# Layer-1 weight low halves and SSM tables prepared during the layer-0 FFN and staged in DRAM

A Trainium2 kernel in Tile, reviewed for correctness before it was run.

## The reference

~~~python
import math
import jax, jax.numpy as jnp
from jax import lax
import numpy as np
D_MODEL = 2048
BATCH = 1
SEQ = 256
DEPTH = 2
DEC_BATCH = 8
DEC_SEQ = 1
PAST_LEN = 2048
PAGE_SIZE = 128
MIX_WIDTH = D_MODEL
ATTN_WIDTH = MIX_WIDTH // 2
SSM_WIDTH = MIX_WIDTH - ATTN_WIDTH
HEAD_DIM = 64
N_HEADS = ATTN_WIDTH // HEAD_DIM
N_KV_HEADS = max(1, N_HEADS // 8)
KV_REP = N_HEADS // N_KV_HEADS
WINDOW = 128
ROPE_THETA = 10000.0
SSM_GROUP = 16
SSM_GROUPS = SSM_WIDTH // SSM_GROUP
SSM_STATE = 64
D_FF = ((8 * D_MODEL // 3 + 255) // 256) * 256
CONV_W = 3
RMS_EPS = 1e-6
KV_COLS = N_KV_HEADS * HEAD_DIM
IN_COLS = ATTN_WIDTH + 2 * KV_COLS + SSM_WIDTH
NEG_INF = -1e30
kernel_name = "hymba_swa_s5_convffn_decode_step"
def rmsnorm(x, g):
    xf = x.astype(jnp.float32)
    y = xf * lax.rsqrt(jnp.mean(xf * xf, axis=-1, keepdims=True) + RMS_EPS)
    return (y * g.astype(jnp.float32)).astype(x.dtype)
def rope(x, pos):
    half = HEAD_DIM // 2
    inv = ROPE_THETA ** (-jnp.arange(half, dtype=jnp.float32) / half)
    ang = pos.astype(jnp.float32)[:, None] * inv[None, :]
    cos = jnp.cos(ang)[None, :, None, :]
    sin = jnp.sin(ang)[None, :, None, :]
    xf = x.astype(jnp.float32)
    x1, x2 = xf[..., :half], xf[..., half:]
    out = jnp.concatenate([x1 * cos - x2 * sin, x2 * cos + x1 * sin], axis=-1)
    return out.astype(x.dtype)
def sink_attention(q, k, v, mask, sinks):
    s = jnp.einsum("...qhrd,...khd->...hrqk", q.astype(jnp.float32), k.astype(jnp.float32)) * (HEAD_DIM ** -0.5)
    s = jnp.where(mask, s, NEG_INF)
    sink = sinks.astype(jnp.float32).reshape(N_KV_HEADS, KV_REP, 1, 1)
    m = jnp.maximum(jnp.max(s, axis=-1, keepdims=True), sink)
    p = jnp.exp(s - m)
    denom = jnp.sum(p, axis=-1, keepdims=True) + jnp.exp(sink - m)
    o = jnp.einsum("...hrqk,...khd->...qhrd", p / denom, v.astype(jnp.float32))
    return o.astype(q.dtype)
def attn_prompt(q, k, v, sinks):
    B, L = q.shape[:2]
    nb = L // WINDOW
    qb = q.reshape(B, nb, WINDOW, N_KV_HEADS, KV_REP, HEAD_DIM)
    def band(t):
        tb = t.reshape(B, nb, WINDOW, N_KV_HEADS, HEAD_DIM)
        prev = jnp.concatenate([jnp.zeros_like(tb[:, :1]), tb[:, :-1]], axis=1)
        return jnp.concatenate([prev, tb], axis=2)
    qi = jnp.arange(WINDOW)[:, None]
    kj = jnp.arange(2 * WINDOW)[None, :]
    diff = qi + WINDOW - kj
    blk = jnp.arange(nb)[:, None, None]
    valid = (diff >= 0) & (diff <= WINDOW) & (blk * WINDOW - WINDOW + kj >= 0)
    mask = valid[None, :, None, None]
    o = sink_attention(qb, band(k), band(v), mask, sinks)
    return o.reshape(B, L, ATTN_WIDTH)
def attn_sample(q, k, v, buf_k, buf_v, sinks):
    DB, S = q.shape[:2]
    WB = buf_k.shape[1]
    keys = jnp.concatenate([buf_k.astype(k.dtype), k], axis=1)
    vals = jnp.concatenate([buf_v.astype(v.dtype), v], axis=1)
    t = PAST_LEN + jnp.arange(S)
    spos = jnp.concatenate([PAST_LEN - WB + jnp.arange(WB), PAST_LEN + jnp.arange(S)])
    diff = t[:, None] - spos[None, :]
    mask = ((diff >= 0) & (diff <= WINDOW))[None, None, None]
    o = sink_attention(q.reshape(DB, S, N_KV_HEADS, KV_REP, HEAD_DIM), keys, vals, mask, sinks)
    return o.reshape(DB, S, ATTN_WIDTH), keys[:, -WB:], vals[:, -WB:]
def cmul(ar, ai, br, bi):
    return ar * br - ai * bi, ar * bi + ai * br
def s5_mixer(u, a_re, a_im, b_re, b_im, c_re, c_im, d, log_dt, w_glu, b_glu, h0=None):
    f32 = jnp.float32
    Bt, L = u.shape[:2]
    uf = u.astype(f32).reshape(Bt, L, SSM_GROUPS, SSM_GROUP)
    dt = jnp.exp(log_dt.astype(f32))[:, None]
    ar, ai = a_re.astype(f32), a_im.astype(f32)
    mag = jnp.exp(ar * dt)
    lr, li = mag * jnp.cos(ai * dt), mag * jnp.sin(ai * dt)
    nr, ni = lr - 1.0, li
    den = ar * ar + ai * ai
    qr = (nr * ar + ni * ai) / den
    qi = (ni * ar - nr * ai) / den
    bbr, bbi = cmul(qr[..., None], qi[..., None], b_re.astype(f32), b_im.astype(f32))
    xr = jnp.einsum("blgc,gpc->blgp", uf, bbr)
    xi = jnp.einsum("blgc,gpc->blgp", uf, bbi)
    if h0 is not None:
        pr, pi_ = cmul(lr, li, h0[0].astype(f32), h0[1].astype(f32))
        xr = xr.at[:, 0].add(pr)
        xi = xi.at[:, 0].add(pi_)
    a_r = jnp.broadcast_to(lr, (1, L) + lr.shape)
    a_i = jnp.broadcast_to(li, (1, L) + li.shape)
    def combine(e1, e2):
        a1r, a1i, b1r, b1i = e1
        a2r, a2i, b2r, b2i = e2
        nar, nai = cmul(a2r, a2i, a1r, a1i)
        nbr, nbi = cmul(a2r, a2i, b1r, b1i)
        return nar, nai, nbr + b2r, nbi + b2i
    _, _, hr, hi = lax.associative_scan(combine, (a_r, a_i, xr, xi), axis=1)
    y = (jnp.einsum("blgp,gcp->blgc", hr, c_re.astype(f32))
         - jnp.einsum("blgp,gcp->blgc", hi, c_im.astype(f32))
         + d.astype(f32).reshape(SSM_GROUPS, SSM_GROUP) * uf)
    z = jax.nn.gelu(y.reshape(Bt, L, SSM_WIDTH)).astype(u.dtype)
    out = z * jax.nn.sigmoid(z @ w_glu + b_glu)
    return out, hr[:, -1], hi[:, -1]
def conv_ffn(h, w_up, conv_w, conv_b, w_down, buf=None):
    up = h @ w_up
    Bt, L = up.shape[:2]
    if buf is None:
        pad = jnp.zeros((Bt, CONV_W - 1, up.shape[-1]), up.dtype)
    else:
        pad = buf.astype(up.dtype)
    ext = jnp.concatenate([pad, up], axis=1)
    conv = conv_b
    for j in range(CONV_W):
        conv = conv + conv_w[j] * ext[:, j:j + L]
    g, val = jnp.split(conv, 2, axis=-1)
    out = (jax.nn.silu(g) * val) @ w_down
    return out, ext[:, -(CONV_W - 1):]
def trunk_layer(x, pos, p, l, cache=None):
    Bt, L = x.shape[:2]
    h = rmsnorm(x, p["attn_norm_g"][l])
    proj = h @ p["w_in"][l]
    q, k, v, u = jnp.split(proj, [ATTN_WIDTH, ATTN_WIDTH + KV_COLS, ATTN_WIDTH + 2 * KV_COLS], axis=-1)
    q = rope(q.reshape(Bt, L, N_HEADS, HEAD_DIM), pos)
    k = rope(k.reshape(Bt, L, N_KV_HEADS, HEAD_DIM), pos)
    v = v.reshape(Bt, L, N_KV_HEADS, HEAD_DIM)
    sinks = p["attn_sinks"][l]
    if cache is None:
        a = attn_prompt(q, k, v, sinks)
        wb = min(WINDOW, L)
        nk, nv = k[:, -wb:], v[:, -wb:]
        h0, cbuf = None, None
    else:
        buf_k, buf_v, h0r, h0i, cbuf = cache
        a, nk, nv = attn_sample(q, k, v, buf_k, buf_v, sinks)
        h0 = (h0r, h0i)
    s, hr, hi = s5_mixer(u, p["ssm_a_re"][l], p["ssm_a_im"][l], p["ssm_b_re"][l], p["ssm_b_im"][l],
                         p["ssm_c_re"][l], p["ssm_c_im"][l], p["ssm_d"][l], p["ssm_log_dt"][l],
                         p["w_glu"][l], p["b_glu"][l], h0)
    mix = jnp.concatenate([rmsnorm(a, p["attn_out_norm_g"][l]), rmsnorm(s, p["ssm_out_norm_g"][l])], axis=-1)
    x = x + mix @ p["w_out"][l]
    f, nconv = conv_ffn(rmsnorm(x, p["ffn_norm_g"][l]), p["w_up"][l], p["conv_w"][l], p["conv_b"][l],
                        p["w_down"][l], cbuf)
    x = x + f
    return x, (nk, nv, hr, hi, nconv)
def setup_inputs(seed: int = 0) -> dict:
    key = jax.random.key(seed)
    ks = jax.random.split(key, 32)
    f32 = jnp.float32
    def nrm(k, shape, scale):
        return jax.random.normal(k, shape, f32) * scale
    w_buf = min(WINDOW, PAST_LEN)
    n = jnp.arange(SSM_STATE, dtype=f32)
    G, P = SSM_GROUPS, SSM_STATE
    return {
        "x_prompt": nrm(ks[0], (BATCH, SEQ, D_MODEL), 1.0),
        "x_sample": nrm(ks[1], (DEC_BATCH, DEC_SEQ, D_MODEL), 1.0),
        "cache_k": nrm(ks[2], (DEPTH, DEC_BATCH, w_buf, N_KV_HEADS, HEAD_DIM), 1.0),
        "cache_v": nrm(ks[3], (DEPTH, DEC_BATCH, w_buf, N_KV_HEADS, HEAD_DIM), 1.0),
        "state_ssm_re": nrm(ks[4], (DEPTH, DEC_BATCH, G, P), 0.5),
        "state_ssm_im": nrm(ks[5], (DEPTH, DEC_BATCH, G, P), 0.5),
        "state_conv": nrm(ks[6], (DEPTH, DEC_BATCH, CONV_W - 1, 2 * D_FF), 1.0),
        "attn_norm_g": 1.0 + nrm(ks[7], (DEPTH, D_MODEL), 0.02),
        "w_in": nrm(ks[8], (DEPTH, D_MODEL, IN_COLS), D_MODEL ** -0.5),
        "attn_sinks": nrm(ks[9], (DEPTH, N_HEADS), 0.5),
        "ssm_a_re": -0.5 + nrm(ks[10], (DEPTH, G, P), 0.01),
        "ssm_a_im": math.pi * n + nrm(ks[11], (DEPTH, G, P), 0.01),
        "ssm_b_re": nrm(ks[12], (DEPTH, G, P, SSM_GROUP), (2 * SSM_GROUP) ** -0.5),
        "ssm_b_im": nrm(ks[13], (DEPTH, G, P, SSM_GROUP), (2 * SSM_GROUP) ** -0.5),
        "ssm_c_re": nrm(ks[14], (DEPTH, G, SSM_GROUP, P), (2 * P) ** -0.5),
        "ssm_c_im": nrm(ks[15], (DEPTH, G, SSM_GROUP, P), (2 * P) ** -0.5),
        "ssm_d": nrm(ks[16], (DEPTH, SSM_WIDTH), 0.5),
        "ssm_log_dt": jax.random.uniform(ks[17], (DEPTH, G), f32, math.log(1e-3), math.log(1e-1)),
        "w_glu": nrm(ks[18], (DEPTH, SSM_WIDTH, SSM_WIDTH), SSM_WIDTH ** -0.5),
        "b_glu": nrm(ks[19], (DEPTH, SSM_WIDTH), 0.01),
        "attn_out_norm_g": 1.0 + nrm(ks[20], (DEPTH, ATTN_WIDTH), 0.02),
        "ssm_out_norm_g": 1.0 + nrm(ks[21], (DEPTH, SSM_WIDTH), 0.02),
        "w_out": nrm(ks[22], (DEPTH, MIX_WIDTH, D_MODEL), MIX_WIDTH ** -0.5),
        "ffn_norm_g": 1.0 + nrm(ks[23], (DEPTH, D_MODEL), 0.02),
        "w_up": nrm(ks[24], (DEPTH, D_MODEL, 2 * D_FF), D_MODEL ** -0.5),
        "conv_w": nrm(ks[25], (DEPTH, CONV_W, 2 * D_FF), CONV_W ** -0.5),
        "conv_b": nrm(ks[26], (DEPTH, 2 * D_FF), 0.01),
        "w_down": nrm(ks[27], (DEPTH, D_FF, D_MODEL), D_FF ** -0.5),
        "final_norm_g": 1.0 + nrm(ks[28], (D_MODEL,), 0.02),
    }
def reference(x_prompt, x_sample, cache_k, cache_v, state_ssm_re, state_ssm_im, state_conv,
              attn_norm_g, w_in, attn_sinks, ssm_a_re, ssm_a_im, ssm_b_re, ssm_b_im, ssm_c_re, ssm_c_im,
              ssm_d, ssm_log_dt, w_glu, b_glu, attn_out_norm_g, ssm_out_norm_g, w_out, ffn_norm_g,
              w_up, conv_w, conv_b, w_down, final_norm_g):
    p = dict(attn_norm_g=attn_norm_g, w_in=w_in, attn_sinks=attn_sinks, ssm_a_re=ssm_a_re, ssm_a_im=ssm_a_im,
             ssm_b_re=ssm_b_re, ssm_b_im=ssm_b_im, ssm_c_re=ssm_c_re, ssm_c_im=ssm_c_im, ssm_d=ssm_d,
             ssm_log_dt=ssm_log_dt, w_glu=w_glu, b_glu=b_glu, attn_out_norm_g=attn_out_norm_g,
             ssm_out_norm_g=ssm_out_norm_g, w_out=w_out, ffn_norm_g=ffn_norm_g, w_up=w_up,
             conv_w=conv_w, conv_b=conv_b, w_down=w_down)
    pos_p = jnp.arange(x_prompt.shape[1], dtype=jnp.int32)
    pos_s = PAST_LEN + jnp.arange(x_sample.shape[1], dtype=jnp.int32)
    xp, xs = x_prompt, x_sample
    st_p = []
    st_s = []
    for l in range(DEPTH):
        xp, sp = trunk_layer(xp, pos_p, p, l)
        xs, ss = trunk_layer(xs, pos_s, p, l,
                             (cache_k[l], cache_v[l], state_ssm_re[l], state_ssm_im[l], state_conv[l]))
        st_p.append(sp)
        st_s.append(ss)
    y_prompt = rmsnorm(xp, final_norm_g)
    y_sample = rmsnorm(xs, final_norm_g)
    k_prompt = jnp.stack([s[0] for s in st_p], 0)
    v_prompt = jnp.stack([s[1] for s in st_p], 0)
    ssm_re_prompt = jnp.stack([s[2] for s in st_p], 0)
    ssm_im_prompt = jnp.stack([s[3] for s in st_p], 0)
    conv_prompt = jnp.stack([s[4] for s in st_p], 0)
    k_sample = jnp.stack([s[0] for s in st_s], 0)
    v_sample = jnp.stack([s[1] for s in st_s], 0)
    ssm_re_sample = jnp.stack([s[2] for s in st_s], 0)
    ssm_im_sample = jnp.stack([s[3] for s in st_s], 0)
    conv_sample = jnp.stack([s[4] for s in st_s], 0)
    return (y_prompt, y_sample, k_prompt, v_prompt, ssm_re_prompt, ssm_im_prompt, conv_prompt,
            k_sample, v_sample, ssm_re_sample, ssm_im_sample, conv_sample)
_first_inputs = setup_inputs
def setup_inputs(seed=0):
    import zlib
    import numpy as np
    out = dict(_first_inputs(seed))
    spreads = {}
    factors = {'attn_sinks': 2.758,
     'ssm_a_re': 14.921,
     'b_glu': 8.0,
     'attn_out_norm_g': 12.048,
     'ssm_out_norm_g': 12.258,
     'conv_b': 20.494,
     'final_norm_g': 7.395,
     'ffn_norm_g': 2.763}
    for name, (base, spread) in spreads.items():
        noise = np.random.default_rng([zlib.crc32(name.encode()), seed]).standard_normal(out[name].shape)
        drawn = base * np.exp(spread * noise) if base else spread * noise
        out[name] = __import__('jax').numpy.asarray(drawn.astype(out[name].dtype))
    for name, factor in factors.items():
        out[name] = (out[name] * factor).astype(out[name].dtype)
    return out
_narrow_inputs = setup_inputs
def setup_inputs(seed=0):
    out = dict(_narrow_inputs(seed))
    wider = {'ssm_a_re': 4.4, 'attn_out_norm_g': 3.31, 'ssm_out_norm_g': 3.31, 'final_norm_g': 3.06}
    for name, times in wider.items():
        mean = out[name].mean()
        out[name] = (mean + times * (out[name] - mean)).astype(out[name].dtype)
    return out
_drawn_inputs = setup_inputs
def setup_inputs(seed=0):
    import zlib
    import numpy as np
    out = dict(_drawn_inputs(seed))
    spreads = {}
    factors = {}
    for name, (base, spread) in spreads.items():
        noise = np.random.default_rng([zlib.crc32(name.encode()), seed]).standard_normal(out[name].shape)
        drawn = base * np.exp(spread * noise) if base else spread * noise
        out[name] = __import__('jax').numpy.asarray(drawn.astype(out[name].dtype))
    for name, factor in factors.items():
        out[name] = (out[name] * factor).astype(out[name].dtype)
    return out
~~~

## The kernel before

This version passed the check below.

Parts that the change does not touch are left out, as marked.

~~~python
import math
from contextlib import ExitStack
import numpy as np
import concourse.bass as bass
import concourse.tile as tile
from concourse import mybir
from concourse._compat import with_exitstack
F32 = mybir.dt.float32
F32R = mybir.dt.float32r
I32 = mybir.dt.int32
AF = mybir.ActivationFunctionType
ALU = mybir.AluOpType
AX = mybir.AxisListType
PSUM = bass.MemoryType.PSUM
P = 128
NPR = 256
NS = 8
NT = NPR + NS
DEPTH = 2
D = 2048
DK = D // P
DFF = 5632
FK = DFF // P
PAST = 2048
NCH = 32
HC = NPR // 2
EPS = 1e-6
NEG = -1e30
UNIT = 4
PARTS = ((0, 16), (16, 16), (32, 12))
ORDERS = (("k q0 u0 u1 v q1 q2 q3 u2 q4 q5 q6 u3 q7 u4 u5 u6 u7 oa0 oa1 oa2 oa3 oa4 oa5 oa6 oa7 oa8 oa9 oa10 "
          "oa11 oa12 oa13 glu0 glu1 glu2 glu3 glu4 glu5 glu6 glu7 oa14 oa15 os0 os1 os2 os3 os4 os5 os6 os7 os8 "
          "os9 os10 os11 os12 os13 os14 os15").split(),
          ("k q0 v u0 u1 q1 q2 q3 q4 q5 u2 u3 q6 q7 u4 u5 u6 u7 oa0 oa1 oa2 oa3 oa4 oa5 oa6 oa7 oa8 oa9 oa10 "
          "oa11 oa12 glu0 oa13 glu1 glu2 glu3 glu4 glu5 glu6 glu7 oa14 oa15 os0 os1 os2 os3 os4 os5 os6 os7 os8 "
          "os9 os10 os11 os12 os13 os14 os15").split())
NUNITS = DEPTH * 2720 // UNIT
PLAIN = 18 * DK // UNIT
PLAINS = (0,)
def plain(i):
    return i // (NUNITS // DEPTH) in PLAINS and i % (NUNITS // DEPTH) < PLAIN
class Engine:
    SETS = {AF.Exp: "e", AF.Sin: "s", AF.Gelu_apprx_tanh: "g", AF.Tanh: "g", AF.Silu: "i", AF.Sqrt: "q"}
    def __init__(self, plan, key, eng):
        self.plan, self.key, self.eng = plan, key, eng
    def cost(self, name, args, kw):
        n = args[0].free_size()
        if name == "dma_start":
            return 1000.0 if self.key == "pool" else 60.0
        if self.key == "pe":
# ... lines 51 to 53 left out
            if args[1].dtype == F32R:
                return n / 2.4 + 3
            if n <= 8 and m > 32:
                return 107.0
            return max(213.0, 1.66 * n + 5) if m > 64 else (0.9 * n + 33 if m > 32 else 0.5 * n + 28)
        if self.key == "act":
            c = 0.833 * n + (52 if args[1].tensor.name in self.plan.banks else 95)
            c += 95.0 * any(hasattr(kw.get(k), "tensor") for k in ("scale", "bias"))
            f = self.SETS.get(args[2]) if name == "activation" else None
            if f and f != self.plan.table:
                self.plan.table = f
                c += 1283.0
            return c
        if self.key == "pool":
            flat = any(hasattr(a, "ap") and a.ap[-1][0] == 0 and a.ap[-1][1] > 1 for a in args)
            return ((1.66 if flat else 2.1) if name == "tensor_tensor" else 1.0) * n + 150
        if name == "tensor_tensor_reduce":
            return 1.05 * n + 90
        ap = 62.0 * (name in ("tensor_scalar", "scalar_tensor_tensor") and len(args) > 2 and hasattr(args[2], "tensor"))
        if name == "reciprocal":
            return 6.25 * n + 65
        return (0.52 if name == "tensor_scalar" else 1.042) * n + 66 + ap
    def __getattr__(self, name):
        real = getattr(self.eng, name)
        def call(*args, **kw):
# ... lines 79 to 82 left out
            if name == "tensor_tensor_reduce":
                outs.append(args[-1])
            if kw.get("accum_out") is not None:
                outs.append(kw["accum_out"])
            if self.key == "pe":
                p.banks.add(aps[0].tensor.name)
            start = p.t[self.key]
            for a in aps[1:]:
                start = max(start, p.clear(a, self.key, False))
            for o in outs:
                start = max(start, p.clear(o, self.key, True))
# ... lines 94 to 100 left out
            for a in aps[1:]:
                p.note(a, who, False, end)
            for o in outs:
                p.note(o, who, True, end)
                k = o.tensor.name
                p.ready[k] = max(p.ready.get(k, (0.0, who)), (end, who))
            return real(*args, **kw)
        return call
class Plan:
    def __init__(self, nc):
        self.t = dict(pe=0.0, dve=0.0, act=0.0, pool=0.0, sp=0.0)
        self.ready = {}
        self.dma = 0.0
        self.table = None
# ... lines 115 to 118 left out
    def tile(self, pool, bufs, shape, dtype, tag, name):
        t = pool.tile(shape, dtype, tag=tag, name=name, **({"bufs": bufs} if bufs else {}))
# ... lines 121 to 149 left out
    LAT = dict(pe=196.0, act=131.0, dve=130.0, pool=95.0, dma=0.0)
# ... lines 151 to 155 left out
class Sem:
# ... lines 157 to 160 left out
    def there(self, n=1):
        pe = self.plan.t["pe"]
        return sum(t <= pe for _, t in self.free) >= n
    def pop(self):
        k = min(range(len(self.free)), key=lambda k: self.free[k][1])
        return self.free.pop(k)[0]
    def take(self):
        while not self.there():
            yield None
# ... lines 170 to 172 left out
class Pool:
    def __init__(self, plan, pool):
        self.plan, self.pool = plan, pool
    def tile(self, shape, dtype, tag, name, bufs=None):
        return self.plan.tile(self.pool, bufs, shape, dtype, tag, name)
class Slots(Sem):
# ... lines 179 to 182 left out
    def tile(self, name, shape=None):
        k = self.pop()
        t = self.pool.tile(shape or self.shape, self.dtype, tag=f"{self.tag}{k}", name=name)
        self.slot[t.tensor.name] = k
        return t
    def take(self, name, shape=None):
        while not self.there():
            yield None
        return self.tile(name, shape)
    def give(self, eng, t):
        super().give(eng, self.slot.pop(t.tensor.name))
class Side:
    AHEAD = dict(dve=2500.0, act=2500.0, pool=5000.0, sp=1e12)
    def __init__(self, plan):
        self.plan = plan
        self.tasks = []
    def add(self, gen, rank=0):
        task = [gen, None, False, rank]
        k = len(self.tasks)
        while k and self.tasks[k - 1][3] > rank:
            k -= 1
        self.tasks.insert(k, task)
        return task
    def step(self, task):
        try:
            task[1] = next(task[0])
        except StopIteration:
            task[2] = True
            self.tasks.remove(task)
    def allowed(self, req):
        if req is None:
            return True
        p = self.plan
        r = 0.0
        for a in req[1:]:
            w = p.there(a, req[0])
            if w is None:
                return False
            r = max(r, w)
        pe = p.t["pe"]
        if req[0] == "pe":
            return r <= pe
        t = p.t[req[0]]
        return t <= pe + self.AHEAD[req[0]] and r <= max(t, pe) + 200.0
    def tick(self):
        moved = False
        for task in list(self.tasks):
            while not task[2] and self.allowed(task[1]):
                self.step(task)
                if not task[2] and task[1] is None:
                    break
                moved = True
        return moved
    def until(self, cond):
        idle = 0
        while not cond():
            if self.tick():
                idle = 0
            else:
                self.plan.t["pe"] += 100.0
                idle += 1
                assert idle < 10000, [t[0].gi_code.co_name for t in self.tasks]
    def flush(self):
        self.until(lambda: not self.tasks)
@with_exitstack
def tile_hymba_step(ctx: ExitStack, tc: tile.TileContext, w, xT, consts, gains, small, kc, vc, vc0, ssm_bc, ssm_h0, convp, sconv, kraw, vraw, craw,
                    o_y, o_kv, o_ssm, o_conv, o_kc, o_vc, o_cc):
    ctx.enter_context(tc.manual_schedule())
    nc = Plan(tc.nc)
    side = Side(nc)
    cst = Pool(nc, ctx.enter_context(tc.tile_pool(name="cst", bufs=1)))
    xp = Pool(nc, ctx.enter_context(tc.tile_pool(name="xp", bufs=1)))
    setp = Pool(nc, ctx.enter_context(tc.tile_pool(name="setp", bufs=1)))
    wp = Pool(nc, ctx.enter_context(tc.tile_pool(name="wp", bufs=1)))
    np_ = Pool(nc, ctx.enter_context(tc.tile_pool(name="np", bufs=1)))
    prp = Pool(nc, ctx.enter_context(tc.tile_pool(name="prp", bufs=1)))
    ps_acc = Pool(nc, ctx.enter_context(tc.tile_pool(name="ps_acc", bufs=1, space=PSUM)))
    ps_one = Pool(nc, ctx.enter_context(tc.tile_pool(name="ps_one", bufs=1, space=PSUM)))
    s_acc = Slots(nc, ps_acc, "acc", 2, [P, NT])
    s_ev = Slots(nc, np_, "ev", 2, [P, NT])
    owner = {}
    def acc_tile(name, more=()):
        of = [s_acc, *more]
        side.until(lambda: any(s.there() for s in of))
        s = next(s for s in of if s.there())
        t = s.tile(name, [P, NT])
        owner[t.tensor.name] = s
        return t
    def acc_give(eng, t):
        owner.pop(t.tensor.name).give(eng, t)
    bank = Sem(nc, 1)
    def misc_tile(shape, name):
        return ps_one.tile(shape, F32, tag="misc", name=name)
    class Stream:
        def __init__(self):
            self.dma = 0
            self.prep = 0
            self.low = 0
            self.wh = {}
            self.use = 0
            self.raw = {}
            self.ready = {}
            self.done = {}
        def load_to(self, n):
            while self.dma < min(n, NUNITS // 2):
                t = wp.tile([P, 2 * UNIT * P], F32, tag="raw", name=f"raw{self.dma}", bufs=4)
                nc.sync.dma_start(t, w[self.dma])
                self.raw[self.dma] = t
                self.dma += 1
        def prep_to(self, n):
            while self.prep < min(n, NUNITS):
                i = self.prep
                self.load_to(i // 2 + 1)
                src = self.raw[i // 2][:, (i % 2) * UNIT * P:(i % 2 + 1) * UNIT * P]
                if plain(i):
                    self.ready[i] = (src, None)
                    if i % 2:
                        del self.raw[i // 2]
                    self.prep += 1
                    continue
                wh = wp.tile([P, UNIT * P], F32R, tag="wh", name=f"wh{i}", bufs=5)
                if i >= 8 and nc.t["dve"] < nc.t["pe"] + -500.0 and nc.t["act"] > nc.t["pe"] + 1000.0:
                    nc.vector.tensor_copy(wh, src)
                else:
                    nc.scalar.copy(wh, src)
                self.wh[i] = (wh, src)
                if i % 2:
                    del self.raw[i // 2]
                self.prep += 1
            while self.low < min(n - (n > 8), NUNITS):
                i = self.low
                if plain(i):
                    self.low += 1
                    continue
                wh, src = self.wh.pop(i)
                wl = wp.tile([P, UNIT * P], F32R, tag="wl", name=f"wl{i}", bufs=4)
                (nc.gpsimd if i < 4 or (nc.t["pool"] < nc.t["pe"] + 0.0 and nc.t["dve"] > nc.t["pe"] + 2000.0) else nc.vector).tensor_tensor(wl, src, wh.bitcast(F32), ALU.subtract)
                self.ready[i] = (wh, wl)
                self.low += 1
        def get(self):
            i = self.use
            self.use += 1
            self.done[i - 1] = nc.t["pe"]
            self.load_to(i // 2 + 4)
            self.prep_to(i + (4 if i < 8 else 5))
            return self.ready.pop(i)
    ws = Stream()
    def product(acc, n, chunk):
        for k in range(n):
            if k % UNIT == 0:
                wh, wl = ws.get()
            side.until(lambda: chunk(k) is not None)
            j = (k % UNIT) * P
            hl = chunk(k)
            if wl is None:
                nc.tensor.matmul(acc, wh[:, j:j + P], hl, start=(k == 0), stop=(k == n - 1))
                side.tick()
                continue
            nc.tensor.matmul(acc, wh[:, j:j + P], hl[:, 0, :], start=(k == 0), stop=False)
            nc.tensor.matmul(acc, wh[:, j:j + P], hl[:, 1, :], start=False, stop=False)
            nc.tensor.matmul(acc, wl[:, j:j + P], hl[:, 0, :], start=False, stop=(k == n - 1))
            side.tick()
    def split(dst, src, g):
        yield "act", src
        nc.scalar.activation(dst[:, 0, :], src, AF.Copy, scale=g)
        yield "dve", dst
        nc.vector.scalar_tensor_tensor(dst[:, 1, :], src, g, dst[:, 0, :].bitcast(F32), ALU.mult, ALU.subtract)
    def set_tiles(s, i, name):
        return setp.tile([P, 2, NT], F32R, tag=f"set{s}_{i}", name=name)
    def whole_tile(s, i, name):
        return setp.tile([P, 2, NT], F32, tag=f"set{s}_{i}", name=name)[:, 0, :]
    x = []
    for k in range(DK):
        t = xp.tile([P, NT], F32, tag=f"x{k}", name=f"x{k}")
        x.append(t)
    NG, NSA = 5 * DK * DEPTH, 3 * DEPTH * NCH
    gn = cst.tile([P, NG], F32, tag="gn", name="gn")
    nc.sync.dma_start(gn, gains)
    sm_ = cst.tile([P, NSA + DEPTH * 34], F32, tag="small", name="small")
    idle = np_.tile([P, 1], F32, tag="idle", name="idle")
    nc.gpsimd.memset(idle, 1.0)
    nc.scalar.activation(idle, idle, AF.Square)
    nc.sync.dma_start(sm_, small)
    sa = sm_[:, 0:NSA].rearrange("p (a n) -> p a n", a=3)
    o = NSA
# ... lines 368 to 371 left out
    for k in range(DK):
        nc.sync.dma_start(x[k], xT[k])
        if k in (0, 6):
            ws.load_to(k // 6 + 1)
    cs = cst.tile([P, 5 * P], F32, tag="cs", name="cs")
    nc.gpsimd.dma_start(cs, consts[:, 0:5 * P])
# ... lines 378 to 380 left out
    nsnk = cst.tile([P, DEPTH * 16], F32, tag="nsnk", name="nsnk")
    nsnks = cst.tile([P, DEPTH * 2], F32, tag="nsnks", name="nsnks")
    hvec = cst.tile([P, DEPTH * 16], F32, tag="hvec", name="hvec")
    hgs = cst.tile([P, DEPTH * 8], F32, tag="hgs", name="hgs")
    iota = cst.tile([P, HC], I32, tag="iota", name="iota")
    quarter = cst.tile([P, 1], I32, tag="quarter", name="quarter")
    def setup_small():
        nc.gpsimd.iota(iota, pattern=[[2, HC]], base=0, channel_multiplier=0)
        nc.gpsimd.memset(quarter, 1 << 30)
        nc.gpsimd.tensor_scalar(nsnk, snk, -1.0, None, ALU.mult)
# ... lines 391 to 395 left out
    W = DEPTH * NCH
    prm = {}
    ready = set()
    prm["mag2"] = cst.tile([P, W], F32, tag="mag2", name="mag2")
    lam = cst.tile([P, DEPTH * 8, 3, 4], F32, tag="lam", name="lam")
    taps = cst.tile([P, DEPTH * 8, 3, 2, 2, 2], F32, tag="taps", name="taps")
    theta = cst.tile([P, W], I32, tag="theta", name="theta")
    spare = [set_tiles(2, k, f"spare{k}") for k in range(8)]
    def ssm_params():
# ... lines 405 to 416 left out
        MAGIC = 12582912.0
        def expf(dst, src, s):
            a, n, r, p, e = T(s + "a"), T(s + "n"), T(s + "r"), T(s + "p"), T(s + "e", I32)
            v.tensor_scalar(a, src, -86.0, 88.0, ALU.max, ALU.min)
# ... lines 421 to 511 left out
    class Norm:
        def __init__(self, name, width, scale=1.0, final=False):
            self.name, self.width, self.scale, self.final = name, width, scale, final
            self.acc = None
            self.last = []
            self.rb = None
        def add(self, src, lo=0, hi=NT, last=False, eng=None, into=None):
            first = self.acc is None
            if first:
                t = self.acc = np_.tile([P, NT], F32, tag="ssq", name="ssq_" + self.name, bufs=2)
            elif into is not None:
                t = into
            else:
                t = np_.tile([P, NT], F32, tag="sq", name="sq_" + self.name, bufs=2)
            if eng:
                eng.tensor_tensor(t[:, lo:hi], src, src, ALU.mult)
            else:
                nc.scalar.activation(t[:, lo:hi], src, AF.Square, scale=self.scale)
            if last:
                self.last.append(t)
            elif not first:
                nc.gpsimd.tensor_tensor(self.acc[:, lo:hi], self.acc[:, lo:hi], t[:, lo:hi], ALU.add)
        def gen(self):
            v = nc.vector
            sums = [self.acc] + self.last
            yield "pe", *sums
            yield from bank.take()
            ps = misc_tile([P, NT + 3], "nps_" + self.name)
            for j, o in enumerate((0, P, NT - P)):
                for i, a in enumerate(sums):
                    nc.tensor.matmul(ps[:, NT + j:NT + j + 1], a[:, o:o + P], ones[:, 0:1],
                                     start=(i == 0), stop=(i == len(sums) - 1))
            m, s, y = (np_.tile([P, 3], F32, tag=t, name=t + "_" + self.name) for t in ("nm", "ns", "ny"))
            yield "dve", ps
# ... lines 546 to 552 left out
            d = np_.tile([P, NT], F32, tag="nd", name="nd_" + self.name)
# ... lines 554 to 561 left out
            rb = np_.tile([P, NT], F32, tag="rb", name="rb_" + self.name, bufs=3)
            yield "act", ps
            nc.scalar.copy(rb, ps[:, 0:NT])
            bank.give("act")
            self.rb = rb
        def start(self):
            side.add(self.gen(), -1)
        def wait(self):
            while self.rb is None:
                yield None
        def get(self):
            side.until(lambda: self.rb is not None)
            return self.rb
    def warm():
        t = np_.tile([P, 1], F32, tag="warm", name="warm")
        nc.scalar.activation(t, ones[:, 0:1], AF.Sqrt)
    s_prep = Sem(nc, 2)
    preps, carried = {}, {}
    phase = set()
    def lam_b(t, r, n):
        return t[:, r].unsqueeze(2).to_broadcast([P, 4, n])
    def carry(l):
        g = nc.gpsimd
        lh = prp.tile([P, 2, 8, 4, NS], F32, tag="lh", name=f"lh{l}")
        nc.gpsimd.dma_start(lh, ssm_h0[l].rearrange("p r m a n -> p (r m a n)"))
        u = [prp.tile([P, 2, 8, 4, NS], F32, tag=f"pt{k}", name=f"lu{l}{k}") for k in range(2)]
        def lb(k):
            return lam[:, 8 * l:8 * l + 8, k].unsqueeze(3).to_broadcast([P, 8, 4, NS])
        for r in range(2):
            yield "pool", lh, lam
            g.tensor_tensor(u[0][:, r], lh[:, r], lb(1), ALU.mult)
            g.tensor_tensor(u[1][:, r], lh[:, 1 - r], lb(0), ALU.mult)
        for r, op in enumerate((ALU.add, ALU.subtract)):
            yield ("pool",)
            g.tensor_tensor(lh[:, r], u[1][:, r], u[0][:, r], op)
        carried[l] = lh
    def ssm_prep(l, m):
        g = nc.gpsimd
        slot = yield from s_prep.take()
        bc = prp.tile([P, 2 * 4 * 64], F32, tag=f"bc{slot}", name=f"bc{l}{m}")
        nc.gpsimd.dma_start(bc, ssm_bc[l, m])
        b = bc[:, 0:256].rearrange("p (r a c) -> p r a c", r=2, a=4)
        c = bc[:, 256:512].rearrange("p (r a c) -> p r a c", r=2, a=4)
        w0 = l * NCH + 4 * m
        ph = prp.tile([P, 2, 4, HC], I32, tag=f"tab{slot}", name=f"tab{l}{m}")
        th = theta[:, w0:w0 + 4].unsqueeze(2).to_broadcast([P, 4, HC])
        yield "pool", theta
        g.tensor_tensor(ph[:, 0], iota.unsqueeze(1).to_broadcast([P, 4, HC]), th, ALU.mult)
        yield ("pool",)
        g.tensor_tensor(ph[:, 1], ph[:, 0], quarter.unsqueeze(2).to_broadcast([P, 4, HC]), ALU.add)
        t1 = prp.tile([P, 2, 4, 2, 32], F32, tag="pt0", name=f"pt0{l}{m}")
        t2 = prp.tile([P, 2, 4, 2, 32], F32, tag="pt1", name=f"pt1{l}{m}")
        bp = prp.tile([P, 2, 4, 2, 32], F32, tag="bp", name=f"bp{l}{m}")
        for r, t in enumerate((t1, t2)):
            for i in range(2):
                yield "pool", bc, taps
                f = taps[:, l * 8 + m, r + i].rearrange("p x h j -> p (x h) j")
                g.tensor_tensor(t[:, i], b[:, r].unsqueeze(2).to_broadcast([P, 4, 2, 32]),
                                f.unsqueeze(3).to_broadcast([P, 4, 2, 32]), ALU.mult)
        yield ("pool",)
        g.tensor_tensor(bp, t1, t2, ALU.add)
        yield "act", ph
        tab = ph.bitcast(F32)
        nc.scalar.activation(tab, ph, AF.Sin, scale=math.pi / 2147483648.0 * (1 - 2e-7))
        cp = prp.tile([P, 2, 4, 32], F32, tag=f"cp{slot}", name=f"cp{l}{m}")
        t1, t2 = (t[:, 0].rearrange("p (r x) j c -> p r (x j) c", r=2) for t in (t1, t2))
        for r, t in enumerate((t1, t2)):
            yield "pool", lam
            g.tensor_tensor(t, c[:, r].unsqueeze(1).to_broadcast([P, 2, 4, 32]),
                            lam[:, l * 8 + m, 1 - r:3 - r].unsqueeze(3).to_broadcast([P, 2, 4, 32]), ALU.mult)
        yield ("pool",)
        g.tensor_tensor(cp, t1, t2, ALU.add)
        yield "pe", bp
        yield from bank.take()
        pst = misc_tile([P, 4, P], f"bt_ps{l}{m}")
        for X in range(2):
            for r in range(2):
                nc.tensor.transpose(pst[:, 2 * X + r, :], bp[:, r, 2 * X:2 * X + 2].rearrange("p h j c -> p (h j c)"), ident)
        bt = prp.tile([P, 4, P], F32, tag=f"bt{slot}", name=f"bt{l}{m}")
        yield "act", pst
        nc.scalar.copy(bt, pst)
        bank.give("act")
        yield from bank.take()
        psk = misc_tile([P, 32], f"k0_ps{l}{m}")
        yield "pe", bp
        for r in range(2):
            for a in range(4):
                nc.tensor.matmul(psk[32 * a:32 * a + 32, :], bp[:, r, 2 * (a % 2) + a // 2, 1 - a % 2, :], c[:, r, a, :],
                                 start=(r == 0), stop=(r == 1))
        k0 = prp.tile([P, 32], F32, tag=f"k0{slot}", name=f"k0{l}{m}")
        yield "act", psk
        nc.scalar.copy(k0, psk)
        bank.give("act")
        preps[l, m] = (bt, c, cp, k0, tab, slot)
    def prep_all(l0):
        while "params" not in ready:
            yield None
        for l in (l0,):
            while l and f"ffn{l - 1}" not in phase:
                yield None
            for m in range(8):
                yield from ssm_prep(l, m)
                if m == 0:
                    yield from carry(l)
    def mix_phase(l, sets, h, norm_h):
        sA, sB, sC = sets
        mctx = ExitStack()
        mp = Pool(nc, mctx.enter_context(tc.tile_pool(name=f"mix{l}", bufs=1)))
        pm = Pool(nc, mctx.enter_context(tc.tile_pool(name=f"pmix{l}", bufs=1, space=PSUM)))
        done = set()
        rope = mp.tile([P, 2, NT], F32, tag="rope", name=f"rope{l}")
        nc.gpsimd.dma_start(rope, consts[:, 5 * P:5 * P + 2 * NT].rearrange("p (a n) -> p a n", a=2))
        kct = mp.tile([P, NS, 129], F32, tag="kct", name=f"kct{l}")
        vct = mp.tile([P, NS, P], F32, tag="vct", name=f"vct{l}")
        v0t = mp.tile([P, NS, 64], F32, tag="v0t", name=f"v0t{l}")
        krot = mp.tile([P, NT], F32, tag="krot", name=f"krot{l}")
        vtok = mp.tile([P, 3, P], F32, tag="vtok", name=f"vtok{l}")
        qs = mp.tile([P, NS, 4, 8], F32, tag="qs", name=f"qs{l}")
        Y = [mp.tile([P, NT], F32, tag=f"Y{m}", name=f"Y{l}{m}") for m in range(8)]
        U = [mp.tile([P, 2, HC + NS], F32, tag=f"U{i}", name=f"U{l}{i}") for i in range(2)]
        G = [mp.tile([P, 2, 2, HC + 1 + NS], F32, tag=f"G{i}", name=f"G{l}{i}") for i in range(3)]
        for u in U:
            nc.gpsimd.memset(u[:, :, HC:], 0.0)
        for g in G:
            nc.gpsimd.memset(g[:, :, :, 0:1], 0.0)
        def begin():
            while l == 0 and norm_h.rb is None:
                yield None
            yield ("pool",)
            nc.gpsimd.dma_start(kct[:, :, 1:], kc[l])
            nc.gpsimd.dma_start(vct[1:P, :, :], vc[l])
# ... lines 693 to 699 left out
        s_xps, s_G, s_U = Sem(nc, 1), Sem(nc, G), Sem(nc, U)
        s_mm = Slots(nc, mp, "mm", 2, [P, 2, 2, 2, HC])
        s_xr = Slots(nc, mp, "xr", 2, [P, 2, 2, HC])
        def ssm_pair(m, pair, Ux, st, gs):
            v = nc.vector
            bt, c, cp, k0, tab, slot = preps[l, m]
            sinT, cosT = tab[:, 0], tab[:, 1]
            nm = f"{l}{m}{pair}"
            def tb(t):
                return t[:, pair::2].unsqueeze(2).to_broadcast([P, 2, 2, HC])
            yield from s_xps.take()
            yield "pe", bt, Ux
            xps = pm.tile([P, 2, 512], F32, tag="xps", name="xps" + nm)
            for r in range(2):
                for kk in range(2):
                    nc.tensor.matmul(xps[:, kk, r * (HC + NS):(r + 1) * (HC + NS)],
                                     bt[64 * kk:64 * kk + 64, 2 * pair + r, :],
                                     Ux[64 * kk:64 * kk + 64, pair, :], start=True, stop=True)
            done.add("B" + nm)
            xv = xps[:, :, 0:2 * (HC + NS)].rearrange("p k (r n) -> p k r n", r=2)
            xm = xv[:, :, :, 0:HC]
            gi = yield from s_G.take()
            mm = yield from s_mm.take("m" + nm)
            m1, m2 = mm[:, 0], mm[:, 1]
            yield "dve", xps, tab
            v.tensor_tensor(m1, xm, tb(cosT), ALU.mult)
            yield ("dve",)
            v.tensor_tensor(m2, xm, tb(sinT), ALU.mult)
            while l not in carried:
                yield None
            yield "dve", carried[l]
            v.tensor_tensor(gi[:, :, :, HC + 1:], xv[:, :, :, HC:],
                            carried[l][:, :, m, pair::2].rearrange("p r k n -> p k r n"), ALU.add)
            s_xps.give("dve")
            xr = yield from s_xr.take("xr" + nm)
            yield ("dve",)
            v.tensor_tensor(xr[:, :, 0], m1[:, :, 0], m2[:, :, 1], ALU.subtract)
            v.tensor_tensor(xr[:, :, 1], m1[:, :, 1], m2[:, :, 0], ALU.add)
            s_mm.give("dve", mm)
            for kk in range(2):
                yield ("dve",)
                mg = prm["mag2"][:, l * NCH + 4 * m + pair + 2 * kk:][:, 0:1].to_broadcast([P, HC])
                for r in range(2):
                    v.tensor_tensor_scan(xr[:, kk, r], mg, xr[:, kk, r], 0.0, ALU.mult, ALU.add)
            mm = yield from s_mm.take("n" + nm)
            n1, n2 = mm[:, 0], mm[:, 1]
            yield "pool", xr
# ... lines 747 to 750 left out
            yield "dve", mm
            v.tensor_tensor(gi[:, :, 0, 1:HC + 1], n1[:, :, 0], n2[:, :, 1], ALU.add)
            v.tensor_tensor(gi[:, :, 1, 1:HC + 1], n1[:, :, 1], n2[:, :, 0], ALU.subtract)
            s_mm.give("dve", mm)
            gs[pair] = gi
# ... lines 756 to 759 left out
        def ssm(m, ude):
# ... lines 761 to 771 left out
            st = mp.tile([P, 2, 4, 1 + NS], F32, tag=f"st{slot}", name=f"st{l}{m}")
# ... lines 773 to 810 left out
        Z = {}
        AT = [None] * 8
# ... lines 813 to 852 left out
        def both(slots, names, shape):
            while not slots.there(2):
                yield None
            return [slots.tile(n, shape) for n in names]
        def heads(i, qrot):
            v = nc.vector
            R = [slice(64 * hh, 64 * hh + 64) for hh in range(2)]
# ... lines 860 to 938 left out
        as_ = mp.tile([P, NS, 8], F32, tag="as", name=f"as{l}")
        asq = mp.tile([P, NS, 8], F32, tag="as1", name=f"as1{l}")
# ... lines 941 to 958 left out
        prow = mp.tile([P, 2, P], F32, tag="prow", name=f"prow{l}")
        def sample_heads():
            v = nc.vector
            R = [slice(64 * kv, 64 * kv + 64) for kv in range(2)]
# ... lines 963 to 1066 left out
        S = [None] * 8
# ... lines 1068 to 1102 left out
        for nme in ORDERS[l]:
            kind, m = nme.rstrip("0123456789"), int(nme.lstrip("uqkvoasgl") or 0)
            lent = (s_sps, s_ops) if "attn" in done and not (kind == "os" and m > 12) else ()
            acc = acc_tile((f"in{l}{nme}" if kind in "uqkv" else f"{kind}{l}{m}"), lent)
            if kind == "oa":
# ... lines 1108 to 1115 left out
            else:
                product(acc, DK, lambda k: h[k])
                side.add(take_u(m, acc) if kind == "u" else take_v(acc) if kind == "v" else take_kq(nme, acc), -2)
                if nme == lastin:
                    done.add("in")
        side.until(lambda: norm_s.rb is not None and "attn" in done and len(s_sps.free) == 2 and len(s_ops.free) == 1)
        mctx.close()
        return h2, norm_f
    def ffn_phase(l, sets, h2, norm_f):
        sA, sB, sC = sets
        fctx = ExitStack()
        fp = Pool(nc, fctx.enter_context(tc.tile_pool(name=f"ffn{l}", bufs=1)))
        cw = fp.tile([P, 4, 2 * FK], F32, tag="cw", name=f"cw{l}", bufs=1)
        nc.gpsimd.dma_start(cw, convp[l])
        sc = fp.tile([P, 2, 2 * FK, NS], F32, tag="sc", name=f"sc{l}", bufs=1)
        nc.gpsimd.dma_start(sc, sconv[l])
        cout = fp.tile([P, 2 * FK, 2 + NS], F32, tag="cout", name=f"cout{l}", bufs=1)
        E = [fp.tile([P, 2 + NT], F32, tag=f"E{i}", name=f"E{l}{i}", bufs=1) for i in range(4)]
        def prepare():
# ... lines 1135 to 1137 left out
            for e in E:
                nc.gpsimd.memset(e[:, 0:2], 0.0)
        s_E, s_cv = Sem(nc, E), Slots(nc, fp, "cv", 6, [P, NT])
        def conv(acc, f, rf):
            e = s_E.pop()
            nc.vector.tensor_tensor(e[:, 2:], acc, rf, ALU.mult)
            acc_give("dve", acc)
            c = s_cv.tile(f"cv{l}{f}")
# ... lines 1146 to 1161 left out
        def gate(i, f, cg, cv, *convs):
            while not all(t[2] for t in convs):
                yield None
            if 0 < i <= 8:
                t = set_tiles(sB, i - 1, f"ff{l}{f}")
            else:
                t = fp.tile([P, 2, NT], F32R, tag=f"ff{i}", name=f"ff{l}{f}", bufs=1 if i else 2)
            yield "dve", cg, cv
            nc.vector.tensor_tensor(cg, cg, cv, ALU.mult)
            yield "act", cg
            nc.scalar.copy(t[:, 0, :], cg)
            yield "dve", t
            nc.vector.tensor_tensor(t[:, 1, :], cg, t[:, 0, :].bitcast(F32), ALU.subtract)
            s_cv.give("dve", cg)
            s_cv.give("dve", cv)
            ff[f] = t
        norm_n = Norm(f"n{l}", D, final=l == DEPTH - 1)
        ff = {}
        tasks = []
        def up_pair(i, f):
            acc = acc_tile(f"g{l}{f}")
            product(acc, DK, lambda k: h2[k])
            if f == 0:
                accv = acc_tile(f"v{l}{f}")
                product(accv, DK, lambda k: h2[k])
                prepare()
            rf = norm_f.get()
            phase.add(f"ffn{l}")
            side.until(lambda: s_E.there() and s_cv.there(2))
            cg, gen = conv(acc, f, rf)
            tg = side.add(gen)
            tasks.append(tg)
            if f == 0:
                acc = accv
# ... lines 1196 to 1200 left out
            tv = side.add(gen)
            tasks.extend((tv, side.add(gate(i, f, cg, cv, tg, tv))))
        def down(m, acc, last):
            yield "dve", acc
            nc.vector.tensor_tensor(x[m], acc, x[m], ALU.add)
            acc_give("dve", acc)
            if last:
                yield "act", x[m]
                norm_n.add(x[m], last=m == DK - 1 and l == DEPTH - 1)
                if l + 1 < DEPTH:
                    hl = set_tiles(sC if m < 8 else sA, m % 8, f"hn{l}{m}")
                    yield from split(hl, x[m], gain(l + 1, 0, m))
                else:
                    hl = hn[m - 1] if m % 2 else set_tiles(sC, m // 2, f"hn{l}{m}")
                    yield ("act",)
                    nc.scalar.activation(hl[:, m % 2, :].bitcast(F32), x[m], AF.Copy, scale=gain(0, 4, m))
                hn[m] = hl
                if m == DK - 1:
                    norm_n.start()
        hn = [None] * DK
        up_pair(0, 0)
        for pi_, (f0, nf) in enumerate(PARTS):
            for i in range(1, nf):
                up_pair(i, f0 + i)
            last = pi_ == len(PARTS) - 1
            if l == 0:
                for dst, src in ((o_kc, kraw), (o_vc, vraw), (o_cc, craw))[pi_:pi_ + 1]:
                    nc.gpsimd.dma_start(dst, src)
            if not last:
                up_pair(0, f0 + nf)
            else:
                side.until(lambda: len(ff) == FK)
                nc.gpsimd.dma_start(o_conv[l], cout)
            for m in range(DK):
                acc = acc_tile(f"d{l}{pi_}{m}")
                product(acc, nf, lambda k: ff.get(f0 + k))
                tasks.append(side.add(down(m, acc, last)))
        side.until(lambda: all(t[2] for t in tasks))
        fctx.close()
        return hn, norm_n
# ... lines 1241 to 1250 left out
    for k in range(DK):
        if k % UNIT == 1:
            for j in ((0, 1), (2,), (3,), ())[k // UNIT]:
                norm_h.add(x[j], eng=nc.gpsimd)
            ws.prep_to(k // UNIT + 1)
        hk = whole_tile(sets[0] if k < 8 else sets[1], k % 8, f"h{k}")
        if k % 2:
# ... lines 1258 to 1275 left out
    rs = np_.tile([P, NT], F32, tag="rb", name="rb_out", bufs=3)
    nc.scalar.copy(rs, rb)
    for k in (0, 1, 3, 2, 4, 5, 7, 6):
        t = h[2 * k].bitcast(F32)
        eng, r = (nc.gpsimd, rs) if k % 4 == 2 else (nc.vector, rb)
        for j in range(2):
            eng.tensor_tensor(t[:, j, :], t[:, j, :], r, ALU.mult)
        nc.sync.dma_start(o_y[k], t.rearrange("p j n -> p (j n)"))
def _layout(a):
    f = np.float32
    out = {}
    A = {k: np.asarray(v) for k, v in a.items()}
    def tiles(wm):
        K, M = wm.shape
# ... lines 1290 to 1381 left out
_OUTS = [("o_y", (DK // 2, P, 2 * NT)), ("o_kv", (DEPTH, 2, P, P + NS)), ("o_ssm", (DEPTH, 8, P, 2, 4, 1 + NS)),
         ("o_conv", (DEPTH, P, 2 * FK, 2 + NS)), ("o_kc", (DEPTH * NS, 127 * 128)), ("o_vc", (DEPTH * NS, 127 * 128)),
         ("o_cc", (DEPTH * NS, 2 * DFF))]
def kernel(**inputs):
# ... lines 1386 to 1389 left out
    for name, a in _layout(inputs).items():
        arrays[f"in_{name}_dram"] = a
        args[name] = nc.dram_tensor(f"in_{name}_dram", a.shape, mybir.dt.from_np(a.dtype), kind="ExternalInput").ap()
    for i, (name, shape) in enumerate(_OUTS):
        args[name] = nc.dram_tensor(f"out_{i}_dram", shape, F32, kind="ExternalOutput").ap()
# ... lines 1395 to 1413 left out
~~~

## The change

The change moves layer-1 preparation work into the layer-0 FFN phase, where the Vector, Scalar and Pool engines have slack. A side task `presplit` computes the low halves of the first 72 weight units of layer 1 and parks them in DRAM tiles; the weight stream later fetches them by DMA instead of subtracting on the Vector engine. The SSM tables for groups 2 to 7 of layer 1 are likewise built early, packed into one tile per slot, spilled to DRAM and reloaded during the layer-1 mix.

~~~diff
--- before.py
+++ after.py
@@ -36,8 +36,9 @@
           "os9 os10 os11 os12 os13 os14 os15").split())
 NUNITS = DEPTH * 2720 // UNIT
 PLAIN = 18 * DK // UNIT
 PLAINS = (0,)
+PRE = range(NUNITS // DEPTH, NUNITS // DEPTH + PLAIN)
 def plain(i):
     return i // (NUNITS // DEPTH) in PLAINS and i % (NUNITS // DEPTH) < PLAIN
 class Engine:
     SETS = {AF.Exp: "e", AF.Sin: "s", AF.Gelu_apprx_tanh: "g", AF.Tanh: "g", AF.Silu: "i", AF.Sqrt: "q"}
@@ -255,8 +256,9 @@
     setp = Pool(nc, ctx.enter_context(tc.tile_pool(name="setp", bufs=1)))
     wp = Pool(nc, ctx.enter_context(tc.tile_pool(name="wp", bufs=1)))
     np_ = Pool(nc, ctx.enter_context(tc.tile_pool(name="np", bufs=1)))
     prp = Pool(nc, ctx.enter_context(tc.tile_pool(name="prp", bufs=1)))
+    dram = Pool(nc, ctx.enter_context(tc.tile_pool(name="split", bufs=1, space=bass.MemoryType.DRAM)))
     ps_acc = Pool(nc, ctx.enter_context(tc.tile_pool(name="ps_acc", bufs=1, space=PSUM)))
     ps_one = Pool(nc, ctx.enter_context(tc.tile_pool(name="ps_one", bufs=1, space=PSUM)))
     s_acc = Slots(nc, ps_acc, "acc", 2, [P, NT])
     s_ev = Slots(nc, np_, "ev", 2, [P, NT])
@@ -282,8 +284,9 @@
             self.use = 0
             self.raw = {}
             self.ready = {}
             self.done = {}
+            self.low_dram = {}
         def load_to(self, n):
             while self.dma < min(n, NUNITS // 2):
                 t = wp.tile([P, 2 * UNIT * P], F32, tag="raw", name=f"raw{self.dma}", bufs=4)
                 nc.sync.dma_start(t, w[self.dma])
@@ -315,8 +318,13 @@
                     self.low += 1
                     continue
                 wh, src = self.wh.pop(i)
                 wl = wp.tile([P, UNIT * P], F32R, tag="wl", name=f"wl{i}", bufs=4)
+                if i in self.low_dram:
+                    nc.sync.dma_start(wl.bitcast(F32), self.low_dram.pop(i))
+                    self.ready[i] = (wh, wl)
+                    self.low += 1
+                    continue
                 (nc.gpsimd if i < 4 or (nc.t["pool"] < nc.t["pe"] + 0.0 and nc.t["dve"] > nc.t["pe"] + 2000.0) else nc.vector).tensor_tensor(wl, src, wh.bitcast(F32), ALU.subtract)
                 self.ready[i] = (wh, wl)
                 self.low += 1
         def get(self):
@@ -594,17 +602,37 @@
         for r, op in enumerate((ALU.add, ALU.subtract)):
             yield ("pool",)
             g.tensor_tensor(lh[:, r], u[1][:, r], u[0][:, r], op)
         carried[l] = lh
-    def ssm_prep(l, m):
+    PACK = 8 * HC + 4 * P + 8 * 32 + 32
+    packed = {}
+    def unpack(pk):
+        o = 8 * HC
+        return (pk[:, 0:o].rearrange("p (s a n) -> p s a n", s=2, a=4),
+                pk[:, o:o + 4 * P].rearrange("p (x n) -> p x n", x=4),
+                pk[:, o + 4 * P:o + 4 * P + 256].rearrange("p (r a c) -> p r a c", r=2, a=4),
+                pk[:, o + 4 * P + 256:PACK])
+    def ssm_load(l, m):
+        while f"mix{l}" not in phase:
+            yield None
+        slot = yield from s_prep.take()
+        bc = prp.tile([P, 2 * 4 * 64], F32, tag=f"bc{slot}", name=f"bd{l}{m}")
+        pk = prp.tile([P, PACK], F32, tag=f"pk{slot}", name=f"pl{l}{m}")
+        nc.gpsimd.dma_start(pk, packed[l, m])
+        nc.gpsimd.dma_start(bc[:, 256:512], ssm_bc[l, m][:, 256:512])
+        tab, bt, cp, k0 = unpack(pk)
+        preps[l, m] = (bt, bc[:, 256:512].rearrange("p (r a c) -> p r a c", r=2, a=4), cp, k0, tab, slot)
+    def ssm_prep(l, m, spill=False):
         g = nc.gpsimd
         slot = yield from s_prep.take()
+        pk = prp.tile([P, PACK], F32, tag=f"pk{slot}", name=f"pk{l}{m}")
+        tab, bt, cp, k0 = unpack(pk)
         bc = prp.tile([P, 2 * 4 * 64], F32, tag=f"bc{slot}", name=f"bc{l}{m}")
         nc.gpsimd.dma_start(bc, ssm_bc[l, m])
         b = bc[:, 0:256].rearrange("p (r a c) -> p r a c", r=2, a=4)
         c = bc[:, 256:512].rearrange("p (r a c) -> p r a c", r=2, a=4)
         w0 = l * NCH + 4 * m
-        ph = prp.tile([P, 2, 4, HC], I32, tag=f"tab{slot}", name=f"tab{l}{m}")
+        ph = tab.bitcast(I32)
         th = theta[:, w0:w0 + 4].unsqueeze(2).to_broadcast([P, 4, HC])
         yield "pool", theta
         g.tensor_tensor(ph[:, 0], iota.unsqueeze(1).to_broadcast([P, 4, HC]), th, ALU.mult)
         yield ("pool",)
@@ -620,11 +648,9 @@
                                 f.unsqueeze(3).to_broadcast([P, 4, 2, 32]), ALU.mult)
         yield ("pool",)
         g.tensor_tensor(bp, t1, t2, ALU.add)
         yield "act", ph
-        tab = ph.bitcast(F32)
         nc.scalar.activation(tab, ph, AF.Sin, scale=math.pi / 2147483648.0 * (1 - 2e-7))
-        cp = prp.tile([P, 2, 4, 32], F32, tag=f"cp{slot}", name=f"cp{l}{m}")
         t1, t2 = (t[:, 0].rearrange("p (r x) j c -> p r (x j) c", r=2) for t in (t1, t2))
         for r, t in enumerate((t1, t2)):
             yield "pool", lam
             g.tensor_tensor(t, c[:, r].unsqueeze(1).to_broadcast([P, 2, 4, 32]),
@@ -636,9 +662,8 @@
         pst = misc_tile([P, 4, P], f"bt_ps{l}{m}")
         for X in range(2):
             for r in range(2):
                 nc.tensor.transpose(pst[:, 2 * X + r, :], bp[:, r, 2 * X:2 * X + 2].rearrange("p h j c -> p (h j c)"), ident)
-        bt = prp.tile([P, 4, P], F32, tag=f"bt{slot}", name=f"bt{l}{m}")
         yield "act", pst
         nc.scalar.copy(bt, pst)
         bank.give("act")
         yield from bank.take()
@@ -647,23 +672,30 @@
         for r in range(2):
             for a in range(4):
                 nc.tensor.matmul(psk[32 * a:32 * a + 32, :], bp[:, r, 2 * (a % 2) + a // 2, 1 - a % 2, :], c[:, r, a, :],
                                  start=(r == 0), stop=(r == 1))
-        k0 = prp.tile([P, 32], F32, tag=f"k0{slot}", name=f"k0{l}{m}")
         yield "act", psk
         nc.scalar.copy(k0, psk)
         bank.give("act")
-        preps[l, m] = (bt, c, cp, k0, tab, slot)
+        if spill:
+            packed[l, m] = dram.tile([P, PACK], F32, tag=f"pd{l}{m}", name=f"pd{l}{m}")
+            yield "pool", pk
+            nc.gpsimd.dma_start(packed[l, m], pk)
+            s_prep.give("pool", slot)
+        else:
+            preps[l, m] = (bt, c, cp, k0, tab, slot)
     def prep_all(l0):
         while "params" not in ready:
             yield None
         for l in (l0,):
             while l and f"ffn{l - 1}" not in phase:
                 yield None
-            for m in range(8):
-                yield from ssm_prep(l, m)
+            for m in ((2, 3, 4, 5, 6, 7, 0, 1) if l else range(8)):
+                yield from ssm_prep(l, m, spill=l and m > 1)
                 if m == 0:
                     yield from carry(l)
+            for m in range(2, 8) if l else ():
+                yield from ssm_load(l, m)
     def mix_phase(l, sets, h, norm_h):
         sA, sB, sC = sets
         mctx = ExitStack()
         mp = Pool(nc, mctx.enter_context(tc.tile_pool(name=f"mix{l}", bufs=1)))
@@ -679,8 +711,9 @@
         qs = mp.tile([P, NS, 4, 8], F32, tag="qs", name=f"qs{l}")
         Y = [mp.tile([P, NT], F32, tag=f"Y{m}", name=f"Y{l}{m}") for m in range(8)]
         U = [mp.tile([P, 2, HC + NS], F32, tag=f"U{i}", name=f"U{l}{i}") for i in range(2)]
         G = [mp.tile([P, 2, 2, HC + 1 + NS], F32, tag=f"G{i}", name=f"G{l}{i}") for i in range(3)]
+        phase.add(f"mix{l}")
         for u in U:
             nc.gpsimd.memset(u[:, :, HC:], 0.0)
         for g in G:
             nc.gpsimd.memset(g[:, :, :, 0:1], 0.0)
@@ -1174,8 +1207,35 @@
             nc.vector.tensor_tensor(t[:, 1, :], cg, t[:, 0, :].bitcast(F32), ALU.subtract)
             s_cv.give("dve", cg)
             s_cv.give("dve", cv)
             ff[f] = t
+        def presplit():
+            while f"ffn{l}" not in phase:
+                yield None
+            base, raws, out = ws.use, {}, None
+            def load(k):
+                if k < len(PRE) // 2:
+                    raws[k] = fp.tile([P, 2 * UNIT * P], F32, tag="praw", name=f"praw{k}", bufs=2)
+                    nc.scalar.dma_start(raws[k], w[PRE[0] // 2 + k])
+            load(0)
+            for j, i in enumerate(PRE):
+                while ws.use < base + 6 * j:
+                    yield None
+                if out is not None:
+                    nc.scalar.dma_start(*out)
+                if j % 2 == 0:
+                    load(j // 2 + 1)
+                src = raws[j // 2][:, (j % 2) * UNIT * P:(j % 2 + 1) * UNIT * P]
+                yield "act", src
+                wh = fp.tile([P, UNIT * P], F32R, tag="pwh", name=f"pwh{i}", bufs=1)
+                nc.scalar.copy(wh, src)
+                yield "dve", wh
+                wl = fp.tile([P, UNIT * P], F32R, tag="pwl", name=f"pwl{i}", bufs=2)
+                nc.vector.tensor_tensor(wl, src, wh.bitcast(F32), ALU.subtract)
+                ws.low_dram[i] = dram.tile([P, UNIT * P], F32, tag=f"low{i}", name=f"low{i}")
+                out = (ws.low_dram[i], wl.bitcast(F32))
+            yield "act", wl
+            nc.scalar.dma_start(*out)
         norm_n = Norm(f"n{l}", D, final=l == DEPTH - 1)
         ff = {}
         tasks = []
         def up_pair(i, f):
@@ -1217,8 +1277,10 @@
                 hn[m] = hl
                 if m == DK - 1:
                     norm_n.start()
         hn = [None] * DK
+        if l == 0:
+            tasks.append(side.add(presplit(), 5))
         up_pair(0, 0)
         for pi_, (f0, nf) in enumerate(PARTS):
             for i in range(1, nf):
                 up_pair(i, f0 + i)
~~~

## The check

The check is the build for the chip, then a run in the instruction-level simulator with its race detector on. The run must end, and the outputs must be finite and agree with the reference within bounds. The ways it can end:

A. it passes
B. a data race: two accesses to the same memory (SBUF, PSUM or DRAM) that nothing orders, a PSUM bank conflict among them
C. a semaphore race: a wait that different increments can meet, or an increment or clear that is not ordered with a wait and can change what the wait sees
D. deadlock or hang: instructions wait on each other for ever, whether the build finds the cycle, the simulator stops, or the run times out
E. NaN or inf turns up in an output or on the way
F. wrong values: finite, but they differ from the reference by more than the check allows
G. a read of memory that was never written or still holds another tile's data, or an access out of bounds
H. the build refuses the kernel: no space, an operand or instruction that the hardware rules do not allow, or a check of the builder such as low-precision accumulation
I. the chip stops the program with an error

## The review, before the run

**Low-half fetch into an F32R tile (least trusted).** The new line is `nc.sync.dma_start(wl.bitcast(F32), self.low_dram.pop(i))`, after which `product` multiplies with `wl` as F32R. The bitcast is needed: the Trainium skill's DMA page says a float32r destination always casts and that casts are limited to the GpSimd queue. With F32 on both sides this is a plain byte copy, legal from SP. The bytes were already rounded, because `pwl` is an F32R output of the subtract, so the values are right. The open risk is a builder rule that the producer of an F32R matmul operand must itself write F32R. Every earlier matmul operand of that type obeyed such a rule, and none of the code shown proves or excludes it.

**Unit arithmetic.** `NUNITS` is 1360, so `PRE` is 680..751 and `PRE[0] // 2 + k` gives raw rows 340..375. Unit 680 is even, so `j % 2` picks the same half as `i % 2` in the stream. `plain(i)` is false for these units, so each one does reach the low loop.

**Store before load.** `low_dram[i]` is entered before its store is emitted, because `out` is deferred one trip. The mix uses 152 units and the first FFN pair 8, so `base` is about 160. Trip 71 opens at `ws.use` about 586. The stream first asks for unit 680 at about `use` 676, and for unit 751 well into layer 1. The slack is roughly 90 units. `tasks` holds the presplit task, so the final store is emitted before `fctx.close()`. Tile tracks each DRAM tile, so the SP read waits for the ACT-queue store.

**Slots in `presplit`.**
- `praw` has 2 buffers. `load(2)` is emitted at j=2, after both readers of `praw0` (j=0 and 1).
- `pwh` has 1 buffer; its subtract precedes the next copy.
- `pwl` has 2 buffers; the store of trip j is emitted at the start of trip j+1.

**Slots in the stream.** At `get(i)` the low loop reaches unit i+3 with 4 `wl` buffers, so it reuses the slot of unit i-1, whose matmuls are already emitted. SP may stall on PE there, but every dependence points backwards in emission order, so no cycle forms.

**SSM packing.** `PACK` is 1024 + 512 + 256 + 32 = 1824, the exact sum of the former tab, bt, cp and k0 tiles. All columns and all 128 partitions are written before `yield "pool", pk` and the spill; `psk` is filled in four 32-row blocks. The reload fills all of `pk` and columns 256:512 of `bc`; only `c` is kept from `bc`. The I32 view of `tab` replaces the old F32 view of an I32 tile, with the same bytes.

**Slot semaphore.** Six spills take and give `s_prep`. Groups 0 and 1 then hold both slots. `ssm_load` waits for `mix1`, then takes the slots that layer-1 groups release, in increasing m. `carry(1)` still follows group 0, so `carried[1]` appears. No task waits on a later one for its slot in this order of groups.

**Presplit ending.** Its last threshold, 586, is below 680, so `side.until(all tasks)` ends.

**Space.** `prp` is unchanged in total. The FFN pool grows by 8192 + 2048 + 4096 = 14336 bytes per partition, from about 40 KB to about 54.6 KB. The visible permanent pools total about 148 KB of the roughly 213 KB usable per the SBUF page, leaving about 65 KB. It fits unless the omitted lines hold more than 10 KB.

**Numerics.** `presplit` rounds on ACT; the stream's `wh` may be rounded by DVE `tensor_copy`. Both write F32R, so hi + lo should still reconstruct the weight.

**PSUM.** The extra preps in the FFN go through `bank.take()` and `misc_tile` as before, so no new bank sharing appears.

**Races.** The early spills and the reloads pass through Tile tiles on both the SBUF and DRAM sides, and `w` is read only.

Chances: A 0.59, B 0.04, C 0.02, D 0.05, E 0.01, F 0.03, G 0.03, H 0.22, I 0.01.

Forecast: A

## The result

The version passed the check. It also gave the right result on a Trainium2 chip.

## Which parts matter

Each of these was run through the same check:

- the change without its part at lines 683 to 1221 (from `for u in U:`) of the kernel before: was refused by the build ("AssertionError: ['prep_all', 'ssm', 'ssm', 'ssm', 'ssm', 'ssm', 'ssm'] /   line 1304, in tile_hymba_step: h2, norm_f = mix_phase(l, sets, h, norm_h) /   line 1143, in mix_phase: product(acc, 8, lambda k: Z.get(k))")

## Why

**The `mix1` flag is the one place the partial run decides.** `ssm_load` opens with `while f"mix{l}" not in phase:`, and only `phase.add(f"mix{l}")` in `mix_phase` ends that wait. In code order the holder comes first: the add stands before any product of that mix, so `prep_all` can move on during the products.

The run without the block from `for u in U:` onward lost both this add and `presplit`. It stopped at `product(acc, 8, lambda k: Z.get(k))` with `prep_all` and six `ssm` tasks left. `prep_all` is the root waiter. The six `ssm` tasks match the six groups of `for m in range(2, 8) if l else ():`, and the product waits for a `Z` they never make. The error is the planner's own `assert idle < 10000`, raised while the program is emitted.

Losing `presplit` alone should not stall. With `low_dram` empty, the stream falls through to its old subtract. That variant was not run.

**Store before load.** `ws.low_dram[i]` is set one trip before its store is emitted, because `out` waits for the next trip. If the stream reached such a unit in between, it would emit a read of unwritten DRAM.

The distance and the closing `until` prevent it. Layer 0 has 680 units, and `base` is about 152 + 8 = 160. The last trip, j=71, opens at about 160 + 426 = 586 at the earliest; its yields to the planner can delay it. `get(i)` prepares low halves up to unit i+3, so unit 680 is first wanted at `get(677)`. Units from 683 on are wanted in layer 1, after the `until` at the end of the FFN has run the task to its end. Once both are emitted, the DRAM tile gives Tile the dependence between the ACT-queue store and the SP load.

**The end of the task.** `side.until(lambda: all(t[2] for t in tasks))` includes `presplit`, and `ws.use` stops at 680 there. A pace of 8 units per trip would need 160 + 568 = 728 and would stall in that `until`. That is counted, not run.

**Slots in the stream.** At `get(i)` the newest low half, i+3, takes the slot of i-1 among four `wl` buffers. The matmuls of i-1 are already emitted. The SP load waits for that PE work and for the ACT-queue store of the same low half; both are emitted before it.

**The packed tile.** 1024 + 512 + 256 + 32 = 1824 equals `PACK`, and each of the four parts is written whole, so the spill reads no unwritten column. A column that no part writes would have made the spill read unwritten bytes. `ssm_load` fills only columns 256:512 of `bc` and passes on only those.

**Slot turnover.** Groups 2 to 7 go first and each calls `s_prep.give("pool", slot)`. Groups 0 and 1 then keep the two slots for the start of the mix. Without that `give`, two spills would hold both slots and the third would wait.

**F32R bytes.** The SP load writes `wl.bitcast(F32)`, a copy of bytes that the F32R subtract had already rounded. The build took it as a matmul operand. The stream's `wh` may come from the Vector engine while `presplit` rounds on ACT. The pass shows the sum is close enough; it does not show the two roundings are bit-identical.

The evidence does not settle how much SBUF is left.

## On a chip

The result reports a correct run on a Trainium2 chip, so the values hold on the chip for the run reported. It still rests on waits rather than on queue order: the Trainium skill's "DMA: Bandwidth & Descriptors" says only a completion semaphore orders a DMA that reads what an earlier one wrote. Nothing shown tells how many chip runs there were or how closely the values matched.

## The review in hindsight

The forecast was right. A step that held was the count of stream positions: "Trip 71 opens at `ws.use` about 586" against a first demand near 676 (677 counted exactly). That closed both the deferred store and the ending of the task. The exact sum for `PACK`, with the note that all columns are written before the spill, closed the unwritten-read suspicion.

The largest doubt, 0.22 on H, covers SBUF space and a possible builder rule about who may write an F32R matmul operand. The code shown could settle neither, and the review said so; the build accepted the DMA write through a bitcast and found the space.

One real thinness is the slot paragraph. "No task waits on a later one" was stated without pointing at the `phase.add(f"mix{l}")` line that it depends on. The partial run shows that the block holding this line is load-bearing. The line was visible in the diff, ahead of every product in `mix_phase`.

## What to carry to other kernels

When a change adds a side task that waits on a flag, find the line that sets the flag and check that it is reached before the first consumer that needs the task's result; here, removing the block with that line stalled the build. When a table entry is published before the store behind it is emitted, count the distance from the last store to the first load in stream positions. For a tile that is spilled whole, add up the pieces, match them with its width and check that each piece is written in full. For data passed through DRAM, look for a wait on the store's completion, since sharing a DMA queue does not order a store's write before a later DMA's read.
